# A change to a kernel

A Trainium2 kernel in raw Bass. Each change is traced through the code before it is run; then its result is given, and at the end why.

## The inputs

From the reference program:

~~~python
D_MODEL = 1024
BATCH = 1
SEQ = 512
DEPTH = 2
DEC_BATCH = 1
DEC_SEQ = 32
PAST_LEN = 128
CHUNK = 64
Q_BLOCK = 128
HEAD_DIM = 64
ROPE_THETA = 10000.0
NORM_EPS = 1e-6
A_HEADS = 6
IDX_HEADS = 4
IDX_DIM = 64
TOPK_MAX = 256
B_HEADS = 6
FORGET_BIAS_INIT = 3.0
POOL_WINDOWS = (2, 4, 8, 16)
POOL_GROUPS = 4
POOL_GROUP_DIM = 64
POOL_WIDTH = POOL_GROUPS * POOL_GROUP_DIM
POOL_HIST = max(POOL_WINDOWS) - 1
D_FF = 2816
N_EXPERTS = 8
TOP_K_EXPERTS = 2
D_FF_EXPERT = 1408
N_DENSE = (DEPTH + 1) // 2
N_MOE = DEPTH // 2
IN_SIZES = (A_HEADS * HEAD_DIM, HEAD_DIM, HEAD_DIM, IDX_HEADS * IDX_DIM, IDX_HEADS, IDX_DIM,
            B_HEADS * HEAD_DIM, B_HEADS * HEAD_DIM, B_HEADS * HEAD_DIM, B_HEADS, POOL_WIDTH, 3 * D_MODEL)
IN_SPLITS = tuple(int(v) for v in np.cumsum(IN_SIZES)[:-1])
N_IN = int(sum(IN_SIZES))
kernel_name = 'hybrid_streaming_encoder_step'
~~~

The reference program's inputs, by name, type and shape:

~~~text
x_prompt: float32 [1, 512, 1024]
x_sample: float32 [1, 32, 1024]
cache_a_kvi: float32 [2, 1, 128, 3, 64]
cache_b_kv: float32 [2, 1, 128, 2, 6, 64]
cache_b_logf: float32 [2, 1, 128, 6]
state_c_pool: float32 [2, 1, 15, 256]
c_prompt: float32 [1, 1024]
c_sample: float32 [1, 1024]
ada_w: float32 [2, 1024, 6144]
ada_b: float32 [2, 6144]
norm_mix_g: float32 [2, 1024]
w_in: float32 [2, 1024, 5322]
b_forget: float32 [2, 6]
pool_w: float32 [2, 4, 64, 64]
pool_scale: float32 [2, 256]
w_br_a: float32 [2, 384, 1024]
w_br_b: float32 [2, 384, 1024]
w_br_c: float32 [2, 256, 1024]
w_out: float32 [2, 1024, 1024]
norm_ffn_g: float32 [2, 1024]
ffn_w_gate: float32 [1, 1024, 2816]
ffn_w_up: float32 [1, 1024, 2816]
ffn_w_down: float32 [1, 2816, 1024]
moe_router_w: float32 [1, 1024, 8]
moe_router_b: float32 [1, 8]
moe_w_gate: float32 [1, 8, 1024, 1408]
moe_w_up: float32 [1, 8, 1024, 1408]
moe_w_down: float32 [1, 8, 1408, 1024]
final_norm_g: float32 [1024]
~~~

## The kernel

This version passes the check below. Parts that the changes do not touch are left out, as marked.

~~~python
import concourse.bass as bass
from concourse import mybir
from concourse.alu_op_type import AluOpType as ALU
from contextlib import ExitStack
FP = mybir.dt.float32
BF = mybir.dt.bfloat16
ACT = mybir.ActivationFunctionType
AX = mybir.AxisListType
ds = bass.ds
P = 128
D = 1024
KD = D // P
SEQ, DEC, PAST = 512, 32, 128
NTOK = SEQ + DEC
HALF = NTOK // 2
DEPTH = 2
TILES = SEQ // P + 1
SAMPLE = TILES - 1
HD = 64
AH = BH = 6
IH = 4
CHUNK = 64
K_PROMPT = min(256, SEQ // 4)
K_SAMPLE = min(256, (DEC + PAST) // 4)
NEXP = 8
FEXP = 1408
FB = FEXP // P
EXPERTS = (2, NEXP)
NORM_EPS = 1e-6
NEG = -1e30
LOWEST = -3e38
AQ, AK, AV, IQ = 0, 384, 448, 512
IW, IK = 768, 772
BQ, BK, BV = 836, 1220, 1604
BF_, CU, GL = 1988, 1994, 2250
ZW = GL
ZB = 250
ZITER, ZBODY = 3, 3
N_IN = GL + 3 * D
PW = 256
HIST = 15
NSLOT = 4
SLOT = 2048
V_ADAB, V_NMIX, V_NFFN, V_PSC, V_FIN, V_C, V_ROWS = 0, 48, 56, 64, 66, 74, 90
M_SH1, M_SC1, M_G1, M_SH2, M_SC2, M_G2 = 0, 8, 16, 24, 32, 40
KW = [128, 256, 384, 512, PAST + DEC]
ROWS = [P, P, P, P, DEC]
MOFF = [0, 128, 384, 768, 1280]
MTOT = 1440
KEYS = SEQ + PAST + DEC
KCOL = [0, 0, 0, 0, SEQ]
def tok(t):
    return slice(t * P, t * P + ROWS[t])
def keycol(t):
    return slice(t * P, (t + 1) * P) if t < SAMPLE else slice(SEQ + PAST, KEYS)
class Ring:
    def __init__(self):
        self.used, self.fills, self.last, self.plan = 0, [0] * NSLOT, [None] * NSLOT, {}
    def phase(self, name, iters, dmas):
        n = len(dmas)
        per = [0] * NSLOT
        after = []
        for j, m in enumerate(dmas):
            per[j % NSLOT] += m
            after.append(per[j % NSLOT])
        back = []
        for j in range(min(NSLOT, n)):
            mine = [i for i in range(n) if i % NSLOT == j][-1]
            d = [n - mine] if iters > 1 else []
            if self.last[j] is not None:
                d.append(self.used - self.last[j])
            back.append(min(d) if self.last[j] is not None else None)
        self.plan[name] = (self.used, list(self.fills), per, after, n, back)
        for s in range(NSLOT):
            self.fills[s] += iters * per[s]
        for j in range(n):
            self.last[j % NSLOT] = self.used + (iters - 1) * n + j
        self.used += iters * n
    def full(self, name, it, j):
        _, fills, per, after, _, _ = self.plan[name]
        return (it * per[j % NSLOT] + (fills[j % NSLOT] + after[j])) * 16
    def free(self, name, it, j):
        used, _, _, _, n, back = self.plan[name]
        if j >= NSLOT:
            return it * n + (used + j - NSLOT + 2)
        if back[j] is None:
            return None
        return it * n + (used - back[j] + 2)
class Chain:
    def __init__(self, eng, sem):
        self.eng, self.sem, self.base, self.k = eng, sem, 0, 0
    def link(self, ins):
        self.k += 1
        ins.then_inc(self.sem, 1)
        self.eng.wait_ge(self.sem, self.base + self.k)
    def enter(self, it, start, per):
        self.total = self.base + self.k
        self.base, self.k, self.per = (it - start) * per + self.total, 0, per
    def leave(self, iters):
        assert self.k == self.per, (self.k, self.per)
        self.base, self.k = self.total + iters * self.per, 0
def encoder_step(nc, t_in, t_out):
    ring = Ring()
    for L in range(DEPTH):
        ring.phase(("ada", L), 6, [1] * 4)
        ring.phase(("z", L), ZITER, [1] * ZBODY)
        ring.phase(("gates", L), 3, [1] * 4)
        ring.phase(("branch", L), 2, [3] * 2)
        ring.phase(("out", L), 2, [1] * 2)
        ring.phase(("ffn", L), EXPERTS[L], [2] * FB + [1] * KD)
    ctx = ExitStack()
    with ctx:
        def sb(name, shape, dt=FP):
            return ctx.enter_context(nc.sbuf_tensor(name, shape, dt))
        def sem(name):
            return ctx.enter_context(nc.semaphore(name))
        xT = sb("xT", [P, KD, NTOK])
        hT = sb("hT", [P, KD, NTOK])
        z = sb("z", [P, TILES, ZW])
        gT = sb("gT", [P, 3 * KD, NTOK])
        slots = sb("slots", [P, NSLOT, SLOT])
        oT = sb("oT", [P, KD, NTOK])
# ... lines 123 to 128 left out
        ones = sb("ones", [P, P])
# ... lines 130 to 144 left out
        nmax = sb("nmax", [P, 12])
        rsum = sb("rsum", [P, 2, AH])
        rinv = sb("rinv", [P, 2, AH])
        xin = z[:, :, 0:D]
        vrow = gT[:, 0, 0:2 * P].rearrange("p (l n) -> p l n", l=2)
        sq = hT
        oTf = oT[:, :, :].rearrange("p k n -> p (k n)")
        score = oTf[:, 0:1312]
        SOFF = [None, 0, 256, 640, 1152]
# ... lines 154 to 168 left out
        probsT = [pp[:, 1, i, :] for i in range(2)]
        poolm = pp[:, :, :, :].rearrange("p a b n -> p (a b) n")
        zf = z[:, :, :].rearrange("p t n -> p (t n)")
        hid = zf[:, 0:FB * NTOK].rearrange("p (f n) -> p f n", f=FB)
        sg = [zf[:, (FB + i) * NTOK:(FB + i + 1) * NTOK] for i in range(2)]
        gateT = zf[0:NEXP, (FB + 2) * NTOK:(FB + 3) * NTOK]
        r0 = (FB + 3) * NTOK
        rt = [zf[:, r0 + 40 * i:r0 + 40 * (i + 1)].rearrange("p (t e) -> p t e", t=TILES) for i in range(8)]
        gbc = gT[:, 0:NEXP, :]
        ps = ctx.enter_context(nc.psum_tensor("ps", [P, 8, 512], FP))
        def pair(i):
            return ps[:, 2 * i:2 * i + 2, 0:HALF]
        def halves(ap):
            return ap.rearrange("p (a n) -> p a n", a=2)
        slot_full = [sem(f"slot_full{s}") for s in range(NSLOT)]
        block_begun = sem("block_begun")
        ada_done = sem("ada_done")
        x_loaded = sem("x_loaded")
        consts_loaded = sem("consts_loaded")
        vrow_loaded = sem("vrow_loaded")
# ... lines 189 to 194 left out
        sq_ready, ms_ready, v_ready, root_ready = sem("sq_ready"), sem("ms_ready"), sem("v_ready"), sem("root_ready")
        normed, h_ready = sem("normed"), sem("h_ready")
        x_upd = sem("x_upd")
# ... lines 198 to 212 left out
        o_evac, ot_ready, ot_evac = sem("o_evac"), sem("ot_ready"), sem("ot_evac")
        b_ready, b_evac, m_ready = sem("b_ready"), sem("b_evac"), sem("m_ready")
        r_ready = sem("r_ready")
        fg_ready, fu_ready, sg_ready, sgg_ready, hid_ready = (sem("fg_ready"), sem("fu_ready"), sem("sg_ready"),
                                                              sem("sgg_ready"), sem("hid_ready"))
        fd_ready = sem("fd_ready")
        rl_ready, gate_ready, gt_ready, gt_evac, gb_ready, gb_evac = (sem("rl_ready"), sem("gate_ready"), sem("gt_ready"),
                                                                      sem("gt_evac"), sem("gb_ready"), sem("gb_evac"))
        rexp_in, rexp_out = sem("rexp_in"), sem("rexp_out")
        y_ready, y_evac = sem("y_ready"), sem("y_evac")
        outs_done, y_sent = sem("outs_done"), sem("y_sent")
        act_chain, dve_chain = sem("act_chain"), sem("dve_chain")
        NZ = ZITER * ZBODY * TILES
        NATT = TILES * 2 * AH
        NTM = TILES * 2
        def xu(L, stage):
            base = sum(KD * (1 + EXPERTS[l]) for l in range(L))
            return base + {"start": 0, "out": KD, "ffn": KD * (1 + EXPERTS[L])}[stage]
        fexp_base = [0, EXPERTS[0]]
        items = [(t, m, h) for t in (SAMPLE, 0, 1, 2, 3) for m in range(2) for h in range(AH)]
        def key_blocks(t):
            if t == SAMPLE:
                return [(0, PAST, "past"), (PAST, DEC, SAMPLE)]
            return [(s * P, P, s) for s in range(t + 1)]
        at_groups = [("past", None)] + [(kind, t) for t in range(TILES) for kind in ("a", "bq", "bk")]
        at_on_act = [kind in ("a", "bk") for kind, _ in at_groups]
        N_AT = len(at_groups)
        N_AT_ACT = sum(at_on_act)
        N_AT_DVE = N_AT - N_AT_ACT
        block = ctx.enter_context(nc.Block())
        @block.sync
        def _(sp):
            sp.dma_start(xin[:, 0:SAMPLE, :], t_in["x_prompt"][0].rearrange("(t p) d -> p t d", p=P)).then_inc(x_loaded, 16)
            sp.dma_start(xin[0:DEC, SAMPLE, :], t_in["x_sample"][0]).then_inc(x_loaded, 16)
            def fill(name, it, j, pieces):
                need = ring.free(name, it, j)
                if need is not None:
                    sp.wait_ge(block_begun, need)
                for dst, src in pieces:
                    sp.dma_start(dst, src).then_inc(slot_full[j % NSLOT], 16)
            def cols(j, w):
                return slots[:, j % NSLOT, 0:KD * w].rearrange("p (k n) -> p k n", k=KD)
            for L in range(DEPTH):
# ... lines 256 to 259 left out
                def ada_fill(it):
                    for j in range(4):
                        fill(("ada", L), it, j, [(cols(j, 256), ada[:, :, ds(it * 1024 + j * 256, 256)])])
                if L == 0:
                    ada_fill(0)
                with sp.Fori(1 if L == 0 else 0, 6) as it:
                    if L == 0:
                        for j in range(4):
                            sp.wait_ge(block_begun, it * 4 + (j - 2))
                            sp.dma_start(cols(j, 256), ada[:, :, ds(it * 1024 + j * 256, 256)]).then_inc(slot_full[j], 16)
                    else:
                        ada_fill(it)
# ... lines 272 to 283 left out
                with sp.Fori(0, 2) as it:
                    for j in range(2):
                        fill(("out", L), it, j, [(cols(j, 256), w_out[:, :, ds(it * 512 + j * 256, 256)])])
                with sp.Fori(0, EXPERTS[L]) as it:
                    for j in range(FB + KD):
                        slot = slots[:, j % NSLOT, :]
                        if j < FB:
# ... lines 291 to 303 left out
                            else:
                                src = t_in["moe_w_down"][0, ds(it, 1)].rearrange("e (f p) n -> p (e f) n", p=P)
                            fill(("ffn", L), it, j, [(dst, src[:, :, d0:d0 + P])])
            sp.wait_ge(y_evac, 2 * TILES)
            sp.dma_start(t_out["y_prompt"][0].rearrange("(t p) d -> p t d", p=P), xin[:, 0:SAMPLE, :]).then_inc(y_sent, 16)
            sp.dma_start(t_out["y_sample"][0], xin[0:DEC, SAMPLE, :]).then_inc(y_sent, 16)
            sp.wait_ge(y_sent, 32)
            sp.wait_ge(outs_done, 160 * DEPTH)
        @block.gpsimd
        def _(pool):
# ... lines 314 to 338 left out
                    def rows(name):
                        a = t_out[name][L, 0]
                        return a
# ... lines 342 to 357 left out
        def _(pe):
            mm = nc.tensor.matmul
            def landed(name, it, j):
                pe.wait_ge(slot_full[j % NSLOT], ring.full(name, it, j))
            pe.wait_ge(consts_loaded, 96)
            pe.wait_ge(x_loaded, 32)
# ... lines 364 to 376 left out
                last = nc.tensor.transpose(ps[:, L, 0:V_ROWS], vrow[0:V_ROWS, L, :], ident[0:V_ROWS, 0:V_ROWS])
            last.then_inc(vt_ready, 1)
            pe.wait_ge(memsets, 1)
            def norm_sums(n):
                for k in range(KD):
                    pe.wait_ge(sq_ready, KD * n + k + 1)
                    for h in range(2):
                        last = mm(ps[:, h, 0:HALF], ones[:, :], sq[:, k, h * HALF:(h + 1) * HALF],
                                  start=(k == 0), stop=(k == KD - 1))
                last.then_inc(ms_ready, 1)
            def features(out_pair, lhs, rhs, nk, begins=False, each=None):
                for k in range(nk):
                    if each:
                        each(k)
                    for h in range(2):
                        last = mm(ps[:, 2 * out_pair + h, 0:HALF], lhs(k), rhs(k)[:, h * HALF:(h + 1) * HALF],
                                  start=(k == 0), stop=(k == nk - 1))
                        if begins and k == h == 0:
                            last.then_inc(block_begun, 1)
                return last
            for L in range(DEPTH):
                if L == 0:
                    pe.wait_ge(csil_ready, 1)
                else:
                    pe.wait_ge(x_upd, xu(L - 1, "ffn"))
                with pe.Fori(0, 6) as it:
                    for j in range(4):
                        landed(("ada", L), it, j)
                        w = slots[:, j, :].rearrange("p (k n) -> p k n", k=KD)
                        for f in range(2):
                            for k in range(KD):
                                last = mm(ps[:, 7, ds(it * 16 + (j * 4 + f * 2), 2)], w[:, k, f * P:(f + 1) * P],
                                          csil[:, :, k], start=(k == 0), stop=(k == KD - 1))
                                if f == k == 0:
                                    last.then_inc(block_begun, 1)
                        last.then_inc(ada_done, 1)
                norm_sums(2 * L)
# ... lines 414 to 605 left out
                with pe.Fori(0, 2) as it:
                    pe.wait_ge(m_ready, KD * (L + 1))
                    for j in range(2):
                        landed(("out", L), it, j)
                        w = slots[:, j, :].rearrange("p (k n) -> p k n", k=KD)
                        for f in range(2):
                            g = 2 * j + f
                            if g == 3:
                                pe.wait_ge(x_upd, it * 4 + (xu(L, "start") + 1))
                            last = features(g, lambda k: w[:, k, f * P:(f + 1) * P], lambda k: gT[:, k, :], KD, f == 0)
                            last.then_inc(r_ready, 1)
                    pe.wait_ge(x_upd, it * 4 + (xu(L, "start") + 3))
                pe.wait_ge(x_upd, xu(L, "out"))
                norm_sums(2 * L + 1)
                pe.wait_ge(h_ready, KD * (2 * L + 2))
                if L == 1:
                    for t in range(TILES):
                        for k in range(KD):
                            last = mm(ps[0:ROWS[t], 4, t * NEXP:(t + 1) * NEXP], hT[:, k, tok(t)], rw[:, k, :],
                                      start=(k == 0), stop=(k == KD - 1))
                    last.then_inc(rl_ready, 1)
                    pe.wait_ge(gate_ready, 1)
                    for t in range(TILES):
# ... lines 629 to 633 left out
                    for e in range(NEXP):
# ... lines 635 to 638 left out
                                      gateT[:, h * HALF:(h + 1) * HALF], start=True, stop=True)
                        last.then_inc(gb_ready, 1)
                    pe.wait_ge(gb_evac, NEXP)
                with pe.Fori(0, EXPERTS[L]) as it:
                    n0 = fexp_base[L]
                    for f in range(FB):
                        landed(("ffn", L), it, f)
                        w = slots[:, f % NSLOT, :].rearrange("p (w k n) -> p w k n", w=2, k=KD)
                        q = 2 * (f % 2)
                        if f < 2:
                            pe.wait_ge(x_upd, it * KD + (xu(L, "out") - (1 if f == 0 else 0)))
                        else:
                            pe.wait_ge(sg_ready, it * FB + (n0 * FB + f - 1))
                        features(q, lambda k: w[:, 0, k, :], lambda k: hT[:, k, :], KD, True).then_inc(fg_ready, 1)
                        if f == 0:
                            pe.wait_ge(x_upd, it * KD + xu(L, "out"))
                        if f >= 2:
                            pe.wait_ge(hid_ready, it * FB + (n0 * FB + f - 1))
                        features(q + 1, lambda k: w[:, 1, k, :], lambda k: hT[:, k, :], KD)\
                            .then_inc(fu_ready, 1)
                    for d in range(KD):
                        landed(("ffn", L), it, FB + d)
                        w = slots[:, (FB + d) % NSLOT, 0:FB * P].rearrange("p (f n) -> p f n", f=FB)
                        if d < 2:
                            pe.wait_ge(hid_ready, it * FB + (n0 * FB + FB - 1))
                        elif d >= 4:
                            pe.wait_ge(x_upd, it * KD + (xu(L, "out") + d - 3))
                        def hid_there(k):
                            if d == 0 and k == FB - 1:
                                pe.wait_ge(hid_ready, it * FB + (n0 * FB + FB))
                        features((d + 2) % 4, lambda k: w[:, k, :], lambda k: hid[:, k, :], FB, True, hid_there)\
                            .then_inc(fd_ready, 1)
            pe.wait_ge(x_upd, xu(DEPTH - 1, "ffn"))
            norm_sums(2 * DEPTH)
            pe.wait_ge(h_ready, KD * (2 * DEPTH + 1))
            for t in range(TILES):
                for g in range(2):
# ... lines 676 to 683 left out
        def _(act):
            ch = Chain(act, act_chain)
            A = nc.scalar.activation
# ... lines 687 to 694 left out
            def norm(n, x_there, gain, shift, stage_mod):
                for k in range(KD):
                    if x_there is not None:
                        act.wait_ge(x_upd, x_there + k + 1)
                    elif k == 0:
                        act.wait_ge(xt_evac, 10)
                    A(sq[:, k, :], xT[:, k, :], ACT.Square).then_inc(sq_ready, 1)
                act.wait_ge(v_ready, n + 1)
                A(oT[:, 1, :], oT[:, 0, :], ACT.Sqrt).then_inc(root_ready, 1)
                if stage_mod:
                    act.wait_ge(mod_ready, stage_mod)
                for k in range(KD):
                    act.wait_ge(normed, KD * n + k + 1)
                    for s, c in ((0, slice(0, SEQ)), (1, slice(SEQ, NTOK))):
                        if shift is None:
                            last = A(hT[:, k, c], hT[:, k, c], ACT.Copy, scale=gain(k, s))
                        else:
                            last = A(hT[:, k, c], hT[:, k, c], ACT.Identity, scale=gain(k, s), bias=shift(k, s))
                    last.then_inc(h_ready, 1)
            for L in range(DEPTH):
                norm(2 * L, xu(L - 1, "ffn") - KD if L else None, lambda k, s: scl[:, 0, k, s:s + 1],
# ... lines 716 to 758 left out
                def ot_copy(j):
                    t, m, h = items[j]
                    tm = j // AH
                    act.wait_ge(ot_ready, NTM * L + tm + 1)
                    A(oT[:, 3 * m:3 * m + 3, tok(t)],
                      ps[:, 7, 0:384].rearrange("p (q n) -> p q n", q=3)[:, :, 0:ROWS[t]], ACT.Copy).then_inc(ot_evac, 1)
                for i in range(NATT):
                    t, m, h = items[i]
# ... lines 767 to 780 left out
                if L == 1:
# ... lines 782 to 784 left out
                    A(gateT[:, 0:SEQ], ps[0:NEXP, 5, :], ACT.Copy)
                    A(gateT[:, SEQ:NTOK], ps[0:NEXP, 6, 0:DEC], ACT.Copy).then_inc(gt_evac, 1)
                    for e in range(NEXP):
                        act.wait_ge(gb_ready, e + 1)
                        A(halves(gbc[:, e, :]), pair(e % 2), ACT.Copy).then_inc(gb_evac, 1)
                act.wait_ge(outs_done, 160 * (L + 1))
                with act.Fori(0, EXPERTS[L]) as it:
                    n0 = fexp_base[L]
                    for f in range(FB):
                        act.wait_ge(fg_ready, it * FB + (n0 * FB + f + 1))
                        if f >= 2:
                            act.wait_ge(hid_ready, it * FB + (n0 * FB + f - 1))
                        A(halves(sg[f % 2]), pair(2 * (f % 2)), ACT.Silu).then_inc(sg_ready, 1)
            norm(2 * DEPTH, xu(DEPTH - 1, "ffn") - KD, lambda k, s: vecT[:, 0, V_FIN + k:V_FIN + k + 1], None, 0)
            for i in range(2 * TILES):
                t, g = i // 2, i % 2
                act.wait_ge(y_ready, i + 1)
                A(xin[0:ROWS[t], t, g * 512:(g + 1) * 512], ps[0:ROWS[t], i % 8, :], ACT.Copy).then_inc(y_evac, 1)
        @block.vector
        def _(dve):
            ch = Chain(dve, dve_chain)
            V = nc.vector
            V.memset(ones[:, :], 1.0).then_inc(memsets, 1)
            ch.link(V.memset(amask[:, 0:P], 0.0))
            ch.link(V.memset(amask[0:HD, HD:P], NEG))
# ... lines 810 to 817 left out
            def stats(n):
                v, s, r, t = (oT[:, i, :] for i in range(4))
                dve.wait_ge(ms_ready, n + 1)
                V.tensor_scalar(halves(v), pair(0), 1.0 / D, NORM_EPS, ALU.mult, ALU.add).then_inc(v_ready, 1)
                dve.wait_ge(root_ready, n + 1)
                ch.link(V.reciprocal(r, s))
                ch.link(V.tensor_tensor(t, r, r, ALU.mult))
                ch.link(V.tensor_tensor(t, t, v, ALU.mult))
                ch.link(V.tensor_scalar(t, t, -0.5, 1.5, ALU.mult, ALU.add))
                ch.link(V.tensor_tensor(r, r, t, ALU.mult))
                for k in range(KD):
                    V.tensor_tensor(hT[:, k, :], xT[:, k, :], r, ALU.mult).then_inc(normed, 1)
            for L in range(DEPTH):
# ... lines 831 to 974 left out
                with dve.Fori(0, 2) as it:
                    ch.enter(it, 0, 4)
                    for d in range(4):
                        def blk(i):
                            return gT[:, ds(it * 4 + (i * KD + d), 1), :].rearrange("p e n -> p (e n)")
                        for i in range(3):
                            g = 3 * d + i
                            dve.wait_ge(b_ready, it * 12 + (24 * L + g + 1))
                            V.tensor_tensor(halves(blk(i)), pair(g % 4), halves(blk(i)), ALU.mult).then_inc(b_evac, 1)
                            dve.wait_ge(b_evac, it * 12 + (24 * L + g + 1))
                            if i == 1:
                                ch.link(V.tensor_tensor(blk(0), blk(0), blk(1), ALU.add))
                            if i == 2:
                                V.tensor_tensor(blk(0), blk(0), blk(2), ALU.add).then_inc(m_ready, 1)
                ch.leave(2)
                def residual(pr, k, gate):
                    for s, hh, a, b in ((0, 0, 0, HALF), (0, 1, HALF, SEQ), (1, 1, SEQ, NTOK)):
                        x = xT[:, k, a:b]
                        last = V.scalar_tensor_tensor(x, ps[:, 2 * pr + hh, a - hh * HALF:b - hh * HALF],
                                                      mod[:, gate + k, s:s + 1], x, ALU.mult, ALU.add)
                    last.then_inc(x_upd, 1)
                for d in range(KD):
                    dve.wait_ge(r_ready, KD * L + d + 1)
                    residual(d % 4, d, M_G1)
                dve.wait_ge(x_upd, xu(L, "out"))
                stats(2 * L + 1)
                if L == 1:
                    lg, eq, gt, rk, pre, ex, ga, c2 = rt
                    dve.wait_ge(outs_done, 160 * 2)
                    ch.link(V.memset(lg, 0.0))
                    dve.wait_ge(rl_ready, 1)
                    for a, b, r in ((0, SAMPLE, P), (SAMPLE, TILES, DEC)):
                        ch.link(V.tensor_tensor(lg[0:r, a:b, :],
# ... lines 1008 to 1013 left out
                    second = pre[:, :, 1:2].to_broadcast([P, TILES, NEXP])
                    V.tensor_tensor(ex, lg, first, ALU.subtract).then_inc(rexp_in, 1)
                    V.tensor_tensor(gt, lg, second, ALU.is_gt)
                    ch.link(V.tensor_tensor(eq, lg, second, ALU.is_equal))
# ... lines 1018 to 1026 left out
                    ch.link(V.tensor_reduce(c2[:, :, 0:1], ex, AX.X, ALU.add))
                    ch.link(V.reciprocal(c2[:, :, 1:2], c2[:, :, 0:1]))
                    V.tensor_tensor(ga, ex, c2[:, :, 1:2].to_broadcast([P, TILES, NEXP]), ALU.mult).then_inc(gate_ready, 1)
                dve.wait_ge(outs_done, 160 * (L + 1))
                with dve.Fori(0, EXPERTS[L]) as it:
                    n0 = fexp_base[L]
                    for f in range(FB):
                        dve.wait_ge(sg_ready, it * FB + (n0 * FB + f + 1))
                        if L == 1:
                            V.tensor_tensor(sg[f % 2], sg[f % 2], gbc[:, ds(it, 1), :].rearrange("p e n -> p (e n)"),
                                            ALU.mult).then_inc(sgg_ready, 1)
                            dve.wait_ge(sgg_ready, it * FB + f + 1)
                        dve.wait_ge(fu_ready, it * FB + (n0 * FB + f + 1))
                        V.tensor_tensor(halves(hid[:, f, :]), pair(2 * (f % 2) + 1), halves(sg[f % 2]), ALU.mult)\
                            .then_inc(hid_ready, 1)
                    for d in range(KD):
                        dve.wait_ge(fd_ready, it * KD + (n0 * KD + d + 1))
                        dve.wait_ge(x_upd, it * KD + (xu(L, "out") + d))
                        residual((d + 2) % 4, d, M_G2)
            dve.wait_ge(x_upd, xu(DEPTH - 1, "ffn"))
            stats(2 * DEPTH)
INPUTS = ["x_prompt", "x_sample", "cache_a_kvi", "cache_b_kv", "cache_b_logf", "state_c_pool", "c_prompt", "c_sample",
# ... lines 1049 to 1051 left out
OUTPUTS = [("y_prompt", (1, SEQ, D)), ("y_sample", (1, DEC, D)),
           ("a_kvi_p", (DEPTH, 1, SEQ, 3, HD)), ("b_kv_p", (DEPTH, 1, SEQ, 2, BH, HD)),
           ("logf_p", (DEPTH, 1, SEQ, BH)), ("pool_p", (DEPTH, 1, HIST, PW)),
           ("a_kvi_s", (DEPTH, 1, DEC, 3, HD)), ("b_kv_s", (DEPTH, 1, DEC, 2, BH, HD)),
           ("logf_s", (DEPTH, 1, DEC, BH)), ("pool_s", (DEPTH, 1, HIST, PW))]
def constants():
    import numpy as np
    ident = np.eye(P, dtype=np.float32)
    tri = np.triu(np.ones((P, P), np.float32))
    half = HD // 2
    inv = (np.float32(10000.0) ** (-np.arange(half, dtype=np.float32) / np.float32(half))).astype(np.float32)
    pos = np.zeros((P, TILES), np.float32)
    for t in range(SAMPLE):
        pos[:, t] = t * P + np.arange(P)
    pos[0:DEC, SAMPLE] = PAST + np.arange(DEC)
    ang = (pos[:, :, None] * inv[None, None, :]).astype(np.float32)
    rope = np.stack([np.cos(ang), np.sin(ang)], axis=2).astype(np.float32).reshape(P, TILES * HD)
    pool = np.zeros((P, 4, 512), np.float32)
    s, t = np.arange(P)[:, None], np.arange(P)[None, :]
    for g, w in enumerate((2, 4, 8, 16)):
        c = slice(g * P, (g + 1) * P)
        here = ((t - s >= 0) & (t - s < w)).astype(np.float32)
        pool[:, 0, c] = here / w - ident
        pool[:, 1, c] = here / np.minimum(t + 1, w) - ident
        pool[:, 2, c] = ((t + P - s) < w).astype(np.float32) / w
        pool[0:DEC, 3, g * DEC:(g + 1) * DEC] = (here / w - ident)[0:DEC, 0:DEC]
        hs, ht = np.arange(HIST)[:, None], np.arange(DEC)[None, :]
        pool[0:HIST, 3, P + g * DEC:P + (g + 1) * DEC] = ((ht + HIST - hs) < w).astype(np.float32) / w
    return {"c_ident": ident, "c_tri": tri, "c_rope": rope, "c_pool": pool}
def kernel(**inputs):
    import numpy as np
    import concourse.bacc as bacc
    from concourse.bass_utils import run_bass_kernel_spmd
    nc = bacc.Bacc("TRN2", target_bir_lowering=False, num_devices=1)
    arrays, t_in, t_out = {}, {}, {}
    consts = constants()
    for name in INPUTS + list(consts):
        a = np.ascontiguousarray(consts[name] if name in consts else inputs[name])
        arrays["in_" + name] = a
        t_in[name] = nc.dram_tensor("in_" + name, a.shape, FP, kind="ExternalInput").ap()
    for name, shape in OUTPUTS:
        t_out[name] = nc.dram_tensor("out_" + name, shape, FP, kind="ExternalOutput").ap()
    encoder_step(nc, t_in, t_out)
    r = run_bass_kernel_spmd(nc, [arrays], core_ids=[0])
    return tuple(r.results[0]["out_" + name] for name, _ in OUTPUTS)
~~~

## The check

Each version is built for the chip and then run in the instruction-level simulator with its race detector on. The run must end, and the outputs must be finite and agree with the reference within bounds. A version can fail by a data race, a semaphore race, a deadlock, NaN or inf, wrong values, a read of memory that it has not written, or a refusal by the build. The simulator fills memory that was never written with NaN and refuses most reads of bytes that still belong to an earlier tile.

## Change 1, to the kernel above

~~~diff
--- before.py
+++ after.py
@@ -1,9 +1,11 @@
+import numpy as np
 import concourse.bass as bass
 from concourse import mybir
 from concourse.alu_op_type import AluOpType as ALU
 from contextlib import ExitStack
 FP = mybir.dt.float32
 BF = mybir.dt.bfloat16
+FR = mybir.dt.float32r
 ACT = mybir.ActivationFunctionType
 AX = mybir.AxisListType
 ds = bass.ds
@@ -24,6 +26,7 @@
 K_SAMPLE = min(256, (DEC + PAST) // 4)
 NEXP = 8
 FEXP = 1408
+FLO = 6
 FB = FEXP // P
 EXPERTS = (2, NEXP)
 NORM_EPS = 1e-6
@@ -55,37 +58,40 @@
     return slice(t * P, (t + 1) * P) if t < SAMPLE else slice(SEQ + PAST, KEYS)
 class Ring:
     def __init__(self):
-        self.used, self.fills, self.last, self.plan = 0, [0] * NSLOT, [None] * NSLOT, {}
-    def phase(self, name, iters, dmas):
-        n = len(dmas)
-        per = [0] * NSLOT
-        after = []
+        self.n = {"begun": 0, "split": 0}
+        self.fills, self.last, self.plan = [0] * NSLOT, [None] * NSLOT, {}
+    def phase(self, name, iters, dmas, kind="begun"):
+        n, per, after, own, before = len(dmas), [0] * NSLOT, [], [], []
         for j, m in enumerate(dmas):
             per[j % NSLOT] += m
             after.append(per[j % NSLOT])
-        back = []
         for j in range(min(NSLOT, n)):
             mine = [i for i in range(n) if i % NSLOT == j][-1]
-            d = [n - mine] if iters > 1 else []
-            if self.last[j] is not None:
-                d.append(self.used - self.last[j])
-            back.append(min(d) if self.last[j] is not None else None)
-        self.plan[name] = (self.used, list(self.fills), per, after, n, back)
+            own.append(n - mine if iters > 1 else None)
+            before.append(self.last[j])
+        self.plan[name] = (kind, self.n[kind], list(self.fills), per, after, n, own, before)
         for s in range(NSLOT):
             self.fills[s] += iters * per[s]
         for j in range(n):
-            self.last[j % NSLOT] = self.used + (iters - 1) * n + j
-        self.used += iters * n
+            self.last[j % NSLOT] = (kind, self.n[kind] + (iters - 1) * n + j)
+        self.n[kind] += iters * n
+    def ghost(self):
+        self.n["begun"] += 1
     def full(self, name, it, j):
-        _, fills, per, after, _, _ = self.plan[name]
+        _, _, fills, per, after, _, _, _ = self.plan[name]
         return (it * per[j % NSLOT] + (fills[j % NSLOT] + after[j])) * 16
+    def value(self, kind, index):
+        return index + 2 if kind == "begun" else index * 2 + 2
     def free(self, name, it, j):
-        used, _, _, _, n, back = self.plan[name]
+        kind, first, _, _, _, n, own, before = self.plan[name]
         if j >= NSLOT:
-            return it * n + (used + j - NSLOT + 2)
-        if back[j] is None:
-            return None
-        return it * n + (used - back[j] + 2)
+            return [(kind, self.value(kind, it * n + (first + j - NSLOT)))]
+        out = []
+        if own[j] is not None and not (isinstance(it, int) and it == 0):
+            out.append((kind, self.value(kind, it * n + (first - own[j]))))
+        if before[j] is not None:
+            out.append((before[j][0], self.value(*before[j])))
+        return out
 class Chain:
     def __init__(self, eng, sem):
         self.eng, self.sem, self.base, self.k = eng, sem, 0, 0
@@ -107,11 +113,27 @@
         ring.phase(("gates", L), 3, [1] * 4)
         ring.phase(("branch", L), 2, [3] * 2)
         ring.phase(("out", L), 2, [1] * 2)
-        ring.phase(("ffn", L), EXPERTS[L], [2] * FB + [1] * KD)
+        ring.ghost()
+        ring.phase(("ffn", L), EXPERTS[L], [2] * FB + [1] * KD, "split")
     ctx = ExitStack()
     with ctx:
-        def sb(name, shape, dt=FP):
-            return ctx.enter_context(nc.sbuf_tensor(name, shape, dt))
+        start = nc.sbuf_base
+        start += -start % 64
+        size = nc.sbuf_usable_end - start - 64
+        ctx.enter_context(nc.sbuf_tensor("arena", [P, size // 4], FP))
+        place = {"next": start}
+        def sb(name, shape, dt=FP, over=None):
+            n = int(np.prod(shape[1:])) * (2 if dt == BF else 4)
+            n += -n % 32
+            if over is None:
+                at = place["next"]
+                place["next"] += n
+                assert place["next"] <= start + size, name
+            else:
+                at, room = place[over]
+                assert n <= room, name
+            place[name] = (at, n)
+            return nc.alloc_sbuf_tensor_at(name, shape, dt, offset=at)
         def sem(name):
             return ctx.enter_context(nc.semaphore(name))
         xT = sb("xT", [P, KD, NTOK])
@@ -145,6 +167,9 @@
         nmax = sb("nmax", [P, 12])
         rsum = sb("rsum", [P, 2, AH])
         rinv = sb("rinv", [P, 2, AH])
+        hR = sb("hR", [P, 2, KD, NTOK], FR, over="z")
+        hidR = sb("hidR", [P, 2, FB, NTOK], FR, over="gT")
+        wR = sb("wR", [P, 2, 2, KD * P], FR, over="hT")
         xin = z[:, :, 0:D]
         vrow = gT[:, 0, 0:2 * P].rearrange("p (l n) -> p l n", l=2)
         sq = hT
@@ -169,12 +194,13 @@
         probsT = [pp[:, 1, i, :] for i in range(2)]
         poolm = pp[:, :, :, :].rearrange("p a b n -> p (a b) n")
         zf = z[:, :, :].rearrange("p t n -> p (t n)")
-        hid = zf[:, 0:FB * NTOK].rearrange("p (f n) -> p f n", f=FB)
-        sg = [zf[:, (FB + i) * NTOK:(FB + i + 1) * NTOK] for i in range(2)]
-        gateT = zf[0:NEXP, (FB + 2) * NTOK:(FB + 3) * NTOK]
-        r0 = (FB + 3) * NTOK
+        zq = 2 * KD * NTOK
+        sg = [zf[:, zq + i * NTOK:zq + (i + 1) * NTOK] for i in range(2)]
+        hidf = zf[:, zq + 2 * NTOK:zq + 3 * NTOK]
+        gateT = zf[0:NEXP, zq + 3 * NTOK:zq + 4 * NTOK]
+        r0 = zq + 4 * NTOK
         rt = [zf[:, r0 + 40 * i:r0 + 40 * (i + 1)].rearrange("p (t e) -> p t e", t=TILES) for i in range(8)]
-        gbc = gT[:, 0:NEXP, :]
+        gbc = oT
         ps = ctx.enter_context(nc.psum_tensor("ps", [P, 8, 512], FP))
         def pair(i):
             return ps[:, 2 * i:2 * i + 2, 0:HALF]
@@ -182,6 +208,9 @@
             return ap.rearrange("p (a n) -> p a n", a=2)
         slot_full = [sem(f"slot_full{s}") for s in range(NSLOT)]
         block_begun = sem("block_begun")
+        w_high, w_split = sem("w_high"), sem("w_split")
+        unit_done = [sem("unit_done0"), sem("unit_done1")]
+        h_split = sem("h_split")
         ada_done = sem("ada_done")
         x_loaded = sem("x_loaded")
         consts_loaded = sem("consts_loaded")
@@ -213,9 +242,7 @@
         o_evac, ot_ready, ot_evac = sem("o_evac"), sem("ot_ready"), sem("ot_evac")
         b_ready, b_evac, m_ready = sem("b_ready"), sem("b_evac"), sem("m_ready")
         r_ready = sem("r_ready")
-        fg_ready, fu_ready, sg_ready, sgg_ready, hid_ready = (sem("fg_ready"), sem("fu_ready"), sem("sg_ready"),
-                                                              sem("sgg_ready"), sem("hid_ready"))
-        fd_ready = sem("fd_ready")
+        sg_ready, sgg_ready, hid_ready = sem("sg_ready"), sem("sgg_ready"), sem("hid_ready")
         rl_ready, gate_ready, gt_ready, gt_evac, gb_ready, gb_evac = (sem("rl_ready"), sem("gate_ready"), sem("gt_ready"),
                                                                       sem("gt_evac"), sem("gb_ready"), sem("gb_evac"))
         rexp_in, rexp_out = sem("rexp_in"), sem("rexp_out")
@@ -245,9 +272,8 @@
             sp.dma_start(xin[:, 0:SAMPLE, :], t_in["x_prompt"][0].rearrange("(t p) d -> p t d", p=P)).then_inc(x_loaded, 16)
             sp.dma_start(xin[0:DEC, SAMPLE, :], t_in["x_sample"][0]).then_inc(x_loaded, 16)
             def fill(name, it, j, pieces):
-                need = ring.free(name, it, j)
-                if need is not None:
-                    sp.wait_ge(block_begun, need)
+                for kind, value in ring.free(name, it, j):
+                    sp.wait_ge(block_begun if kind == "begun" else w_split, value)
                 for dst, src in pieces:
                     sp.dma_start(dst, src).then_inc(slot_full[j % NSLOT], 16)
             def cols(j, w):
@@ -284,7 +310,7 @@
                 with sp.Fori(0, 2) as it:
                     for j in range(2):
                         fill(("out", L), it, j, [(cols(j, 256), w_out[:, :, ds(it * 512 + j * 256, 256)])])
-                with sp.Fori(0, EXPERTS[L]) as it:
+                def ffn_fill(it):
                     for j in range(FB + KD):
                         slot = slots[:, j % NSLOT, :]
                         if j < FB:
@@ -304,6 +330,12 @@
                             else:
                                 src = t_in["moe_w_down"][0, ds(it, 1)].rearrange("e (f p) n -> p (e f) n", p=P)
                             fill(("ffn", L), it, j, [(dst, src[:, :, d0:d0 + P])])
+                if L == 0:
+                    for it in range(EXPERTS[0]):
+                        ffn_fill(it)
+                else:
+                    with sp.Fori(0, EXPERTS[L]) as it:
+                        ffn_fill(it)
             sp.wait_ge(y_evac, 2 * TILES)
             sp.dma_start(t_out["y_prompt"][0].rearrange("(t p) d -> p t d", p=P), xin[:, 0:SAMPLE, :]).then_inc(y_sent, 16)
             sp.dma_start(t_out["y_sample"][0], xin[0:DEC, SAMPLE, :]).then_inc(y_sent, 16)
@@ -377,12 +409,14 @@
                 last = nc.tensor.transpose(ps[:, L, 0:V_ROWS], vrow[0:V_ROWS, L, :], ident[0:V_ROWS, 0:V_ROWS])
             last.then_inc(vt_ready, 1)
             pe.wait_ge(memsets, 1)
-            def norm_sums(n):
+            def norm_sums(n, releases=False):
                 for k in range(KD):
                     pe.wait_ge(sq_ready, KD * n + k + 1)
                     for h in range(2):
                         last = mm(ps[:, h, 0:HALF], ones[:, :], sq[:, k, h * HALF:(h + 1) * HALF],
                                   start=(k == 0), stop=(k == KD - 1))
+                        if releases and k == h == 0:
+                            last.then_inc(block_begun, 1)
                 last.then_inc(ms_ready, 1)
             def features(out_pair, lhs, rhs, nk, begins=False, each=None):
                 for k in range(nk):
@@ -616,7 +650,7 @@
                             last.then_inc(r_ready, 1)
                     pe.wait_ge(x_upd, it * 4 + (xu(L, "start") + 3))
                 pe.wait_ge(x_upd, xu(L, "out"))
-                norm_sums(2 * L + 1)
+                norm_sums(2 * L + 1, releases=True)
                 pe.wait_ge(h_ready, KD * (2 * L + 2))
                 if L == 1:
                     for t in range(TILES):
@@ -639,35 +673,50 @@
                                       gateT[:, h * HALF:(h + 1) * HALF], start=True, stop=True)
                         last.then_inc(gb_ready, 1)
                     pe.wait_ge(gb_evac, NEXP)
+                pe.wait_ge(h_split, KD * (L + 1))
+                if L == 0:
+                    pe.wait_ge(m_ready, KD)
+                def split_product(out_pair, buf, nk, rhs, first, last_part, each=None):
+                    for k in range(nk):
+                        if each:
+                            each(k)
+                        for h in range(2):
+                            c = slice(h * HALF, (h + 1) * HALF)
+                            for i, (a, b) in enumerate(((0, 0), (0, 1), (1, 0))):
+                                last = mm(ps[:, 2 * out_pair + h, 0:HALF], wR[:, buf, a, k * P:(k + 1) * P], rhs(k, b)[:, c],
+                                          start=(first and k == 0 and i == 0), stop=(last_part and k == nk - 1 and i == 2))
+                    last.then_inc(unit_done[buf], 1)
                 with pe.Fori(0, EXPERTS[L]) as it:
                     n0 = fexp_base[L]
+                    units = 2 * (FB + KD)
+                    def unit_split(j, w):
+                        pe.wait_ge(w_split, it * units + (n0 * units + 2 * j + w + 1))
                     for f in range(FB):
-                        landed(("ffn", L), it, f)
-                        w = slots[:, f % NSLOT, :].rearrange("p (w k n) -> p w k n", w=2, k=KD)
                         q = 2 * (f % 2)
                         if f < 2:
                             pe.wait_ge(x_upd, it * KD + (xu(L, "out") - (1 if f == 0 else 0)))
                         else:
                             pe.wait_ge(sg_ready, it * FB + (n0 * FB + f - 1))
-                        features(q, lambda k: w[:, 0, k, :], lambda k: hT[:, k, :], KD, True).then_inc(fg_ready, 1)
+                        unit_split(f, 0)
+                        split_product(q, 0, KD, lambda k, b: hR[:, b, k, :], True, True)
                         if f == 0:
                             pe.wait_ge(x_upd, it * KD + xu(L, "out"))
                         if f >= 2:
                             pe.wait_ge(hid_ready, it * FB + (n0 * FB + f - 1))
-                        features(q + 1, lambda k: w[:, 1, k, :], lambda k: hT[:, k, :], KD)\
-                            .then_inc(fu_ready, 1)
+                        unit_split(f, 1)
+                        split_product(q + 1, 1, KD, lambda k, b: hR[:, b, k, :], True, True)
                     for d in range(KD):
-                        landed(("ffn", L), it, FB + d)
-                        w = slots[:, (FB + d) % NSLOT, 0:FB * P].rearrange("p (f n) -> p f n", f=FB)
                         if d < 2:
                             pe.wait_ge(hid_ready, it * FB + (n0 * FB + FB - 1))
                         elif d >= 4:
                             pe.wait_ge(x_upd, it * KD + (xu(L, "out") + d - 3))
                         def hid_there(k):
-                            if d == 0 and k == FB - 1:
+                            if d == 0 and k == FB - FLO - 1:
                                 pe.wait_ge(hid_ready, it * FB + (n0 * FB + FB))
-                        features((d + 2) % 4, lambda k: w[:, k, :], lambda k: hid[:, k, :], FB, True, hid_there)\
-                            .then_inc(fd_ready, 1)
+                        unit_split(FB + d, 0)
+                        split_product((d + 2) % 4, 0, FLO, lambda k, b: hidR[:, b, k, :], True, False)
+                        unit_split(FB + d, 1)
+                        split_product((d + 2) % 4, 1, FB - FLO, lambda k, b: hidR[:, b, FLO + k, :], False, True, hid_there)
             pe.wait_ge(x_upd, xu(DEPTH - 1, "ffn"))
             norm_sums(2 * DEPTH)
             pe.wait_ge(h_ready, KD * (2 * DEPTH + 1))
@@ -787,14 +836,32 @@
                     for e in range(NEXP):
                         act.wait_ge(gb_ready, e + 1)
                         A(halves(gbc[:, e, :]), pair(e % 2), ACT.Copy).then_inc(gb_evac, 1)
-                act.wait_ge(outs_done, 160 * (L + 1))
+                if L == 1:
+                    act.wait_ge(rl_ready, 1)
+                act.wait_ge(h_split, KD * (L + 1))
                 with act.Fori(0, EXPERTS[L]) as it:
                     n0 = fexp_base[L]
-                    for f in range(FB):
-                        act.wait_ge(fg_ready, it * FB + (n0 * FB + f + 1))
+                    nb = FB + KD
+                    def high(j, w):
+                        if w == 0:
+                            act.wait_ge(slot_full[j % NSLOT], ring.full(("ffn", L), it, j))
+                        if j:
+                            act.wait_ge(unit_done[w], it * nb + (n0 * nb + j))
+                        else:
+                            act.wait_ge(x_upd, it * KD + xu(L, "out"))
+                        n = KD * P if j < FB else (FLO if w == 0 else FB - FLO) * P
+                        c0 = w * (KD * P if j < FB else FLO * P)
+                        A(wR[:, w, 0, 0:n], slots[:, j % NSLOT, c0:c0 + n], ACT.Copy).then_inc(w_high, 1)
+                    def silu(f):
+                        act.wait_ge(unit_done[0], it * nb + (n0 * nb + f + 1))
                         if f >= 2:
                             act.wait_ge(hid_ready, it * FB + (n0 * FB + f - 1))
                         A(halves(sg[f % 2]), pair(2 * (f % 2)), ACT.Silu).then_inc(sg_ready, 1)
+                    for j in range(FB + KD):
+                        high(j, 0)
+                        if 1 <= j <= FB:
+                            silu(j - 1)
+                        high(j, 1)
             norm(2 * DEPTH, xu(DEPTH - 1, "ffn") - KD, lambda k, s: vecT[:, 0, V_FIN + k:V_FIN + k + 1], None, 0)
             for i in range(2 * TILES):
                 t, g = i // 2, i % 2
@@ -998,6 +1065,12 @@
                     residual(d % 4, d, M_G1)
                 dve.wait_ge(x_upd, xu(L, "out"))
                 stats(2 * L + 1)
+                dve.wait_ge(outs_done, 160 * (L + 1))
+                for k in range(KD):
+                    dve.wait_ge(h_ready, KD * (2 * L + 1) + k + 1)
+                    ch.link(V.tensor_copy(hR[:, 0, k, :], hT[:, k, :]))
+                    V.tensor_tensor(hR[:, 1, k, :], hT[:, k, :], hR[:, 0, k, :].bitcast(FP), ALU.subtract)\
+                        .then_inc(h_split, 1)
                 if L == 1:
                     lg, eq, gt, rk, pre, ex, ga, c2 = rt
                     dve.wait_ge(outs_done, 160 * 2)
@@ -1027,22 +1100,48 @@
                     ch.link(V.tensor_reduce(c2[:, :, 0:1], ex, AX.X, ALU.add))
                     ch.link(V.reciprocal(c2[:, :, 1:2], c2[:, :, 0:1]))
                     V.tensor_tensor(ga, ex, c2[:, :, 1:2].to_broadcast([P, TILES, NEXP]), ALU.mult).then_inc(gate_ready, 1)
-                dve.wait_ge(outs_done, 160 * (L + 1))
                 with dve.Fori(0, EXPERTS[L]) as it:
                     n0 = fexp_base[L]
-                    for f in range(FB):
+                    units = 2 * (FB + KD)
+                    nb = FB + KD
+                    ch.enter(it, 0, 2 * FB)
+                    def low(j, w):
+                        dve.wait_ge(w_high, it * units + (n0 * units + 2 * j + w + 1))
+                        n = KD * P if j < FB else (FLO if w == 0 else FB - FLO) * P
+                        c0 = w * (KD * P if j < FB else FLO * P)
+                        V.tensor_tensor(wR[:, w, 1, 0:n], slots[:, j % NSLOT, c0:c0 + n], wR[:, w, 0, 0:n].bitcast(FP),
+                                        ALU.subtract).then_inc(w_split, 1)
+                    def gated(f):
                         dve.wait_ge(sg_ready, it * FB + (n0 * FB + f + 1))
+                        V.tensor_tensor(sg[f % 2], sg[f % 2], gbc[:, ds(it, 1), :].rearrange("p e n -> p (e n)"),
+                                        ALU.mult).then_inc(sgg_ready, 1)
+                    def hidden(f):
                         if L == 1:
-                            V.tensor_tensor(sg[f % 2], sg[f % 2], gbc[:, ds(it, 1), :].rearrange("p e n -> p (e n)"),
-                                            ALU.mult).then_inc(sgg_ready, 1)
                             dve.wait_ge(sgg_ready, it * FB + f + 1)
-                        dve.wait_ge(fu_ready, it * FB + (n0 * FB + f + 1))
-                        V.tensor_tensor(halves(hid[:, f, :]), pair(2 * (f % 2) + 1), halves(sg[f % 2]), ALU.mult)\
+                        else:
+                            dve.wait_ge(sg_ready, it * FB + (n0 * FB + f + 1))
+                        dve.wait_ge(unit_done[1], it * nb + (n0 * nb + f + 1))
+                        ch.link(V.tensor_tensor(halves(hidf), pair(2 * (f % 2) + 1), halves(sg[f % 2]), ALU.mult))
+                        ch.link(V.tensor_copy(hidR[:, 0, f, :], hidf))
+                        V.tensor_tensor(hidR[:, 1, f, :], hidf, hidR[:, 0, f, :].bitcast(FP), ALU.subtract)\
                             .then_inc(hid_ready, 1)
-                    for d in range(KD):
-                        dve.wait_ge(fd_ready, it * KD + (n0 * KD + d + 1))
-                        dve.wait_ge(x_upd, it * KD + (xu(L, "out") + d))
-                        residual((d + 2) % 4, d, M_G2)
+                        dve.wait_ge(hid_ready, it * FB + (n0 * FB + f + 1))
+                    for j in range(FB + KD):
+                        low(j, 0)
+                        if L == 1 and 1 <= j <= FB:
+                            gated(j - 1)
+                        low(j, 1)
+                        if 1 <= j <= FB:
+                            hidden(j - 1)
+                        d = j - FB - 1
+                        if d >= 0:
+                            dve.wait_ge(unit_done[1], it * nb + (n0 * nb + FB + d + 1))
+                            dve.wait_ge(x_upd, it * KD + (xu(L, "out") + d))
+                            residual((d + 2) % 4, d, M_G2)
+                    dve.wait_ge(unit_done[1], it * nb + (n0 * nb + FB + KD))
+                    dve.wait_ge(x_upd, it * KD + (xu(L, "out") + KD - 1))
+                    residual((KD + 1) % 4, KD - 1, M_G2)
+                ch.leave(EXPERTS[L])
             dve.wait_ge(x_upd, xu(DEPTH - 1, "ffn"))
             stats(2 * DEPTH)
 INPUTS = ["x_prompt", "x_sample", "cache_a_kvi", "cache_b_kv", "cache_b_logf", "state_c_pool", "c_prompt", "c_sample",
@@ -1055,7 +1154,6 @@
            ("a_kvi_s", (DEPTH, 1, DEC, 3, HD)), ("b_kv_s", (DEPTH, 1, DEC, 2, BH, HD)),
            ("logf_s", (DEPTH, 1, DEC, BH)), ("pool_s", (DEPTH, 1, HIST, PW))]
 def constants():
-    import numpy as np
     ident = np.eye(P, dtype=np.float32)
     tri = np.triu(np.ones((P, P), np.float32))
     half = HD // 2
@@ -1079,7 +1177,6 @@
         pool[0:HIST, 3, P + g * DEC:P + (g + 1) * DEC] = ((ht + HIST - hs) < w).astype(np.float32) / w
     return {"c_ident": ident, "c_tri": tri, "c_rope": rope, "c_pool": pool}
 def kernel(**inputs):
-    import numpy as np
     import concourse.bacc as bacc
     from concourse.bass_utils import run_bass_kernel_spmd
     nc = bacc.Bacc("TRN2", target_bir_lowering=False, num_devices=1)
~~~

### Trace

1. The diff, hunk by hunk.
- Imports and constants: `FR` (float32r), `FLO = 6`.
- `Ring`: two counters, "begun" (`block_begun`) and "split" (`w_split`); `free` returns a list; `ghost` adds one begun.
- Arena: `sb` places tensors by hand. `hR` lies over `z`, `hidR` over `gT`, `wR` over `hT`.
- Views: `sg`, `hidf`, `gateT`, `rt` move to the tail of `z`; `gbc = oT`.
- Semaphores: `w_high`, `w_split`, `unit_done[0..1]`, `h_split` are new; `fg_ready`, `fu_ready`, `fd_ready` go.
- SP: `fill` loops over waits; `ffn_fill` is unrolled for L=0.
- PE: `norm_sums(..., releases=True)`; the ffn uses `split_product` on `wR`, `hR`, `hidR`.
- ACT: `high` copies slots into `wR`, `silu` is interleaved.
- DVE: splits `hT` into `hR`, `low`, `gated`, `hidden`, residuals interleaved.

2. Do the overlays fit? `z` has 5*2250 = 11250 floats. `hR` is 2*8*544 = 8704, `sg` ends at 9792, `hidf` at 10336, `gateT` at 10880, `rt` at 11200. `hidR` is 11968 of 13056 in `gT`. `wR` is 4096 of 4352 in `hT`. All fit. `gbc` needs 8*544, the shape of `oT`.

3. Does the ring hand back a slot too early? The ffn has n = 19, so 38 `w_split` increments per trip. For j >= 4, `index*2+2` at j=4, it=0, L=0 is 2, the split of both units of block 0. `low(0,1)` follows `high(0,1)` through `w_high`, so both readers are finished. In L=1 `first` is 38, and `own` for j=0..3 is 3, 2, 1, 4, that is, blocks 16, 17, 18, 15 of the earlier trip. The last block read by the out phase needs one later begun, which the `k == h == 0` increment of `norm_sums(2L+1)` gives and `ghost` counts. This closes.

4. Can the ffn engines wait in a circle? For j=0, it=0: `high(0,0)` and `high(0,1)` need x_upd >= xu(out), then DVE `low`, then PE units. For j=1: `high(1,0)` waits unit_done[0] >= 1, `silu(0)` needs the same, `high(1,1)` waits unit_done[1] >= 1; DVE runs `low(1,0)`, `low(1,1)`, `hidden(0)`. For f=2, PE waits sg_ready 1 and hid_ready 1, both from step j=1. At j=11, PE's unit (11,0) waits hid_ready 10, made at j=10+1 minus one, i.e. `hidden(9)` in step 10; unit (11,1) waits for 11 from `hidden(10)`, which needs only unit (10,1). The next trip's `high(0,*)` waits for the d=7 residual, which DVE issues after the loop body. No circle. The chain count 2*FB matches two links per `hidden`.

5. Are the PSUM pairs reused safely? Units d=0 and d=1 use pairs 2 and 3, last held by f=9; hid_ready >= 10 covers both readers. d=2 and d=3 use pairs 0 and 1 of f=10, and hid_ready 11 was waited for at d=0. From d=4 on, x_upd xu(out)+d-3 covers the residual four back. `start` is given once per bank and the group spans two units of one pair, so no second group opens in that bank. Closed.

6. Who else uses the bytes of `hT` at the start of the ffn? ACT waits `h_split` >= KD*(L+1), after DVE's last read of `hT`, and in L=1 `rl_ready`, after PE's router reads. The first `wR` write is ordered.

7. And at the end of the ffn? `sq = hT` is unchanged, so the next norm's squares land on `wR`. The line is `act.wait_ge(x_upd, x_there + k + 1)` followed by `A(sq[:, k, :], xT[:, k, :], ACT.Square)`, with `x_there = xu(L - 1, "ffn") - KD`. For L=1, xu(0,"ffn") = 8*(1+2) = 24, so x_there = 16 and k=0 waits for x_upd >= 17. The out phase leaves 8, expert 0 leaves 16, so 17 is the d=0 residual of expert 1, block j=11. Blocks 12 to 18 still use `wR` then. In the old code PE read `hT` only in the gate and up products, so a finished d=0 meant `hT` was free; now it does not.

8. Does ACT's own order close it? ACT reaches the norm only after `high(18, 1)`, which waits unit_done[1] >= 19+18 = 37: the second unit of block 17. That says nothing of units (18,0) and (18,1). DVE has issued residuals d=0..5 before `low(18,0)`, so x_upd reaches 22 and the waits for k=0..5 (17..22) can all be met while PE still has unit (18,0) to run.

9. Which bytes? `sq[:, 0, :]` is floats 0..543 of `hT`. `wR[:, 0, 0, :]` is floats 0..1023, and unit (18,0) reads `wR[:, 0, 0, k*128:...]` for k=0..5, floats 0..767; `low(18,0)` reads the same high part. `sq[:, 2]` and `sq[:, 3]` (1088..2175) reach the low part at 1024..1791. `sq[:, 4]` (2176..2719) reaches unit (18,1)'s high part at 2048..2687. PE's 36 matmuls of unit (18,0) follow unit (17,1), and ACT's last copy is released by that same unit; the Square comes next on ACT.

10. Does another wait stand between? The ffn loop is the last statement in ACT's L body, and `norm(2 * L, ...)` is the first of the next. `x_upd` is the only wait before the squares. No `unit_done` at 38 is waited for until k=7, which needs x_upd 24. The Trainium skill's architecture page states that engines run in parallel and meet only through semaphores, so ACT's write and PE's read are unordered. The final `norm(2 * DEPTH, xu(DEPTH - 1, "ffn") - KD, ...)` has the same shape.

11. Other overlays, briefly. `hR` is written after outs_done 160*(L+1) and the out phase. `hidR` is written once the residuals of the out phase have finished, so PE's `gT` reads are over. `gbc` in `oT` follows stats through gate_ready. The router's inner lines are partly left out.

12. Forecast: the squares of the norm after the ffn overwrite `wR` while PE (and possibly DVE) still reads block 18's weights, with nothing ordering the two. Wrong values could follow, but the race detector should report the unordered pair first. No deadlock or space fault appears ahead of it.

Verdict before the run: it fails with a data race (chance of passing: 4 in 100).

### Result

The version failed with a data race.

~~~text
RaceCondition: Single-core race (core 0)
WRITE(hT_50) without proper synchronization with prior op READ(wR_82) which is PE instruction #5188, but this WRITE is only synchronized with PE instructions through #5183.
Prior Instruction I-4281 :  PE Matmult out=[dt.float32@ps_set+1536:[[4096, 128], [1, 272]]] in=[dt.float32r@hidR_81_set+6256:[[11968, 128], [1, 272]], dt.float32r@wR_82_set:[[4096, 128], [1, 128]]] start_tensor_calc=False stop_tensor_calc=False tile_size=(128, 128) tile_position=(0, 0) 
Current Instruction I-8838 : ACT Activation wait:S[x_upd]>=17 out=[dt.float32@hT_50_set:[[4352, 128], [1, 544]]] in=[dt.float32@xT_49_set:[[4352, 128], [1, 544]], 0, 1, 0] func=ActivationFunctionType.Square  update:S[sq_ready]++1
~~~

## Trying a fix

Steps 7 to 9 found it: the Square waiting for 17 writes `hT_50`, while prior READ #5188 is block 18's unit 0. Bank 3 gives d=7; `hidR` offset 6256 gives b=1, k=0, h=1. ACT covers only #5183. One wait after the ffn loop protects both following norms.

~~~diff
--- before.py
+++ after.py
@@ -863,4 +863,5 @@
                             silu(j - 1)
                         high(j, 1)
+                act.wait_ge(x_upd, xu(L, "ffn"))
             norm(2 * DEPTH, xu(DEPTH - 1, "ffn") - KD, lambda k, s: vecT[:, 0, V_FIN + k:V_FIN + k + 1], None, 0)
             for i in range(2 * TILES):
~~~

The last residual waits for `unit_done[1]` of block 18, so x_upd at 24, and at 96 after the second layer, puts every PE and DVE use of `wR` before the squares. That residual needs only weights ACT has already copied, so no circle forms, and no count or space changes. The remaining risk is a later fault in the second layer's overlays, whose code is partly left out and which the first race kept from running. Chance of passing: 83 in 100.

The patched version passed the check.

The pass confirms that the order after the ffn loop was missing, and that neither a deadlock nor a second race shows behind it, the final norm included; it was not run on a chip. The patch cures the fault. It gives up the overlap of the first squares with the last residuals, and keeps the split, the overlays and the ring. A wait for `unit_done[1]` at 38, and at 190 after the second layer, would order the same bytes without holding the first squares for the last residual. In the try, bank 3 alone fits d=3 as well as d=7; d=7 follows because ACT had already waited for `unit_done[1]` at 37, after which only block 18 is left.

## Why change 1 failed

The rule: a wait orders a write after the earlier uses of its bytes only if the awaited count cannot be reached before the last of those uses, reads and writes alike, has finished. Before the change the down product read `hid`, so a residual of the last expert proved the reads of `hT` over. With `wR` on those bytes, only the last of these residuals, d=7, proves their uses over. The Trainium skill's architecture page calls unsynced access a real hazard, so a chip could compute with overwritten weights (not run).

The trace in hindsight. The forecast was right. Step 8 decided it: `high(18, 1)` reaches only 37; step 9 named the bytes. False: step 4, "needs only unit (10,1)": `hidden(10)` also waits for ACT's `silu(10)`, through sg_ready in layer 0 and through `gated(10)` and sgg_ready in layer 1, and it stands behind `low(11,0)` and `low(11,1)` on DVE. These need only units of block 10 and earlier, so the conclusion of no circle survives. That step's "after the loop body" holds for the `for j` loop; the d=7 residual is still inside the `Fori` body. The failing run stopped before the final norm, where step 10 saw the same shape; the added wait covers it too. The patched version's pass settles the ring, ghost, overlay and deadlock doubts for that check. Step 11's claims about `hR` and `gbc` rested partly on left-out lines, among them the router's.

To carry over. When a new buffer is laid over an old one, recheck every remaining use of either name. For each write, ask whether its waits, together with its engine's own order, still imply that the last read or write of the same bytes under the other name has finished; for each read, ask whether the bytes can have been overwritten under the other name.
